# A change to a kernel

A Trainium2 kernel in Tile for eight cores. Each change is traced through the code before it is run; then its result is given, and at the end why.

## The inputs

From the reference program:

~~~python
D_MODEL = 1024
BATCH = 1
SEQ = 512
DEPTH = 2
CHUNK = 64
EPS = 1e-6
HEAD_DIM = 64
H_A = D_MODEL // (2 * HEAD_DIM)
A_PREV_CHUNKS = 8
MAX_REL_DIST = 256
H_B = D_MODEL // (2 * HEAD_DIM)
H_B_KV = H_B // 4
B_WINDOW = 128
B_PREV_CHUNKS = B_WINDOW // CHUNK
ATTN_PROJ = 3 * H_A * HEAD_DIM + H_B * HEAD_DIM + 2 * H_B_KV * HEAD_DIM
D_INNER = 2 * D_MODEL
SSM_HEAD_DIM = 64
SSM_HEADS = D_INNER // SSM_HEAD_DIM
SSM_GROUPS = 4
SSM_STATE = 128
SSM_CONV = 4
SSD_CHUNK = 64
SSM_CONV_CH = D_INNER + 2 * SSM_GROUPS * SSM_STATE
SSM_PROJ = D_INNER + SSM_CONV_CH + SSM_HEADS
D_FF = ((8 * D_MODEL // 3 + 127) // 128) * 128
FFN_CONV = 3
kernel_name = "chunk_causal_hybrid_attn_ssd_convffn"
_drawn_inputs = setup_float32
def setup_float32(seed: int = 0) -> dict:
    key = jax.random.key(0)
    ks = jax.random.split(key, 24)
    n_even, n_odd = (DEPTH + 1) // 2, DEPTH // 2
    nrm = lambda k, shape, scale: jax.random.normal(k, shape, jnp.float32) * scale
    dt0 = jnp.exp(jax.random.uniform(ks[15], (n_odd, SSM_HEADS), jnp.float32,
                                     np.log(1e-3), np.log(1e-1)))
    return {
        "x": nrm(ks[0], (BATCH, SEQ, D_MODEL), 1.0),
        "norm_mix": 1.0 + nrm(ks[1], (DEPTH, D_MODEL), 0.05),
        "norm_ffn": 1.0 + nrm(ks[2], (DEPTH, D_MODEL), 0.05),
        "attn_w_in": nrm(ks[3], (n_even, D_MODEL, ATTN_PROJ), D_MODEL ** -0.5),
        "attn_w_out": nrm(ks[4], (n_even, (H_A + H_B) * HEAD_DIM, D_MODEL), ((H_A + H_B) * HEAD_DIM) ** -0.5),
        "relpos_table": nrm(ks[5], (n_even, H_A, 2 * MAX_REL_DIST + 1), 0.2),
        "q_norm_a": 1.0 + nrm(ks[6], (n_even, HEAD_DIM), 0.05),
        "k_norm_a": 1.0 + nrm(ks[7], (n_even, HEAD_DIM), 0.05),
        "q_norm_b": 1.0 + nrm(ks[8], (n_even, HEAD_DIM), 0.05),
        "k_norm_b": 1.0 + nrm(ks[9], (n_even, HEAD_DIM), 0.05),
        "sinks": nrm(ks[10], (n_even, H_B), 0.5),
        "ssm_w_in": nrm(ks[11], (n_odd, D_MODEL, SSM_PROJ), D_MODEL ** -0.5),
        "ssm_conv_w": nrm(ks[12], (n_odd, SSM_CONV, SSM_CONV_CH), SSM_CONV ** -0.5),
        "ssm_conv_b": nrm(ks[13], (n_odd, SSM_CONV_CH), 0.02),
        "ssm_dt_bias": dt0 + jnp.log(-jnp.expm1(-dt0)),
        "ssm_a_log": jnp.log(jax.random.uniform(ks[14], (n_odd, SSM_HEADS), jnp.float32, 1.0, 16.0)),
        "ssm_d": 1.0 + nrm(ks[16], (n_odd, SSM_HEADS), 0.1),
        "ssm_norm": 1.0 + nrm(ks[17], (n_odd, D_INNER), 0.05),
        "ssm_w_out": nrm(ks[18], (n_odd, D_INNER, D_MODEL), D_INNER ** -0.5),
        "ffn_w_in": nrm(ks[19], (DEPTH, D_MODEL, 2 * D_FF), D_MODEL ** -0.5),
        "ffn_conv_w": nrm(ks[20], (DEPTH, FFN_CONV, D_FF), FFN_CONV ** -0.5),
        "ffn_conv_b": nrm(ks[21], (DEPTH, D_FF), 0.02),
        "ffn_w_out": nrm(ks[22], (DEPTH, D_FF, D_MODEL), D_FF ** -0.5),
    }
def setup_float32(seed=0):
    import zlib
    import numpy as np
    out = dict(_drawn_inputs(seed))
    spreads = {}
    factors = {'q_norm_a': 8.0,
     'k_norm_a': 8.0,
     'q_norm_b': 5.695,
     'k_norm_b': 4.854,
     'sinks': 3.01,
     'ssm_conv_b': 2.855,
     'ffn_conv_b': 3.706,
     'relpos_table': 3.413}
    for name, (base, spread) in spreads.items():
        noise = np.random.default_rng([zlib.crc32(name.encode()), seed]).standard_normal(out[name].shape)
        drawn = base * np.exp(spread * noise) if base else spread * noise
        out[name] = __import__('jax').numpy.asarray(drawn.astype(out[name].dtype))
    for name, factor in factors.items():
        out[name] = (out[name] * factor).astype(out[name].dtype)
    return out
def setup_inputs():
    return {k: jnp.asarray(v).astype(jnp.bfloat16) for k, v in setup_float32(0).items()}
~~~

## The kernel

This version passes the check below. Parts that the changes do not touch are left out, as marked.

~~~python
import contextlib
import numpy as np
import ml_dtypes
from concourse import mybir
import concourse.bass as bass
AX = ("core_a", "core_b", "hbm")
F32 = mybir.dt.float32
FR_ = mybir.dt.float32r
BF = mybir.dt.bfloat16
AF = mybir.ActivationFunctionType
OP = mybir.AluOpType
NEG = -1.0e30
EPS = 1e-6
G8 = [list(range(8))]
S = 512
NB = 2
T = S // NB
NT = T // 128
def input_shard_spec():
    return {
        "attn_w_out": (None, None, AX),
        "relpos_table": (None, AX, None),
# ... lines 23 to 41 left out
    triu = np.where(np.arange(128)[None, :] >= kl, 1.0, 0.0).astype(np.float32)
# ... lines 43 to 51 left out
HOP = {"PP": 0.0, "PV": 0.2, "PA": 0.2, "VP": 0.13, "AP": 0.15, "AV": 0.16, "VA": 0.13, "VV": 0.13, "AA": 0.14, "DP": 0.0, "DV": 0.0, "DA": 0.0}
class Planner:
    def __init__(self):
        self.free = dict.fromkeys("PVAGD", 0.0)
        self.rdy, self.who, self.done, self.threads = {}, {}, set(), []
        self.now = 0.0
        self.pool = []
        self.in_turn = lambda t, ins: None
        self.table = "L"
        self.lag = 0.0, 0.0
    def ready(self, deps, eng):
        t = 0.0
        for d in sorted(deps, key=lambda d: isinstance(d, str) and d[0] == "@"):
            if isinstance(d, str):
                if d[0] == "@":
                    t += 1.28 if d[1] != self.table else 0.0
                    continue
                if d not in self.done:
                    return None
                t = max(t, self.rdy.get(d, 0.0))
                continue
            n = d.tensor.name
            if n not in self.rdy:
                return None
            t = max(t, self.rdy[n] + (HOP.get(self.who.get(n, "") + eng, 0.13)))
        return t
    def issue(self, eng, dur, reads, writes):
        t = max([self.free[eng], self.now] + [self.ready([r], eng) or 0.0 for r in reads])
        self.free[eng] = t + dur
        for w in writes:
            self.rdy[w.tensor.name] = t + dur
            self.who[w.tensor.name] = eng
        return t + dur
    def spawn(self, gen, prio, lag=None):
        if lag is None:
            lag = self.lag
        if not isinstance(lag, tuple):
            lag = lag, 0.0
        th = [gen, prio, self.now, None, lag]
        self.lag, old = lag, self.lag
        th[3] = next(gen, None)
        self.lag = old
        if th[3] is not None:
            self.threads.append(th)
# ... lines 96 to 116 left out
class Engine:
    def __init__(self, plan, eng, key):
        self._plan, self._eng, self._key = plan, eng, key
    def __getattr__(self, name):
# ... lines 121 to 161 left out
def kernel(tc, ins, outs):
    nc = tc.nc
    out = outs[0]
    SP = nc.sync
    plan = Planner()
    PE, V, A, GP = (Engine(plan, e, k) for e, k in ((nc.tensor, "P"), (nc.vector, "V"), (nc.scalar, "A"), (nc.gpsimd, "G")))
    spawn = plan.spawn
# ... lines 169 to 177 left out
    ext_d = nc.dram_tensor("ext_d", [640], BF)
    nc.scalar.preload_act_table_set("natural_log_exp_and_others")
    st = contextlib.ExitStack()
    with st:
        W = st.enter_context(tc.sbuf_pool(name="wts", bufs=1))
        ps = st.enter_context(tc.psum_pool(name="ps", bufs=8))
        wk = st.enter_context(tc.sbuf_pool(name="wk", bufs=2))
        ET = mybir.EngineType
        st.enter_context(tc.manual_schedule(engines={ET.PE, ET.Activation, ET.DVE}))
        def pt(shape, dt=F32, name="ps"):
            return ps.tile(shape, dt, tag="ps", name=name)
        def mm(o, l, r, start, stop, **kw):
            return PE.matmul(o, l, r, start=start, stop=stop, **kw)
        xin = wk.tile([128, 4, 1024], BF, name="xin", tag="big", bufs=3)
        xsrc = ins["x"][0].rearrange("(t p) d -> p t d", p=128)
        identt = W.tile([128, 128], BF, name="identt")
        bo = W.tile([128, 256], BF, name="bo")
        cb = W.tile([128, 896], BF, name="cb")
        PRa = W.tile([16, 128], BF, name="PRa")
        PRq = W.tile([2, 128], BF, name="PRq")
        PRb = W.tile([20, 128], BF, name="PRb")
        PRc = W.tile([3, 128], BF, name="PRc")
        PRg = W.tile([16, 128], BF, name="PRg")
        wa = W.tile([128, 8, 384], BF, name="wa")
        awi = ins["attn_w_in"]
        cf = W.tile([128, 129], F32, name="cf")
        nc.scalar.dma_start(out=identt[:], in_=id_d[:, :])
        nc.gpsimd.dma_start(out=PRa[0:8, :], in_=ins["norm_mix"][0].rearrange("(k p) -> k p", p=128))
        ext = W.tile([1, 640], BF, name="ext")
# ... lines 207 to 210 left out
        bk = [W.tile([128, 256], BF, name=f"bk{j}") for j in range(2)]
        tab = ins["relpos_table"][0, 0:1, 129:385]
        nc.gpsimd.dma_start(out=bk[0][:], in_=bass.AP(tab.tensor, tab.offset, [[1, 128], [1, 256]]))
        snk = W.tile([1, 2], BF, name="snk")
# ... lines 215 to 217 left out
        slp = W.tile([1, 1], F32, name="slp")
# ... lines 219 to 228 left out
        FR = W.tile([6, 354], BF, name="FR")
        wf = [W.tile([128, 8, 736], BF, name=f"wf{l}") for l in range(2)]
        w2 = [W.tile([128, 8, 3, 128], BF, name=f"w2{l}") for l in range(2)]
        qn = W.tile([128, 2, S], FR_, name="qn")
        zc = W.tile([128, 1], F32, name="zc")
        onesf = W.tile([1, 128], F32, name="onesf")
        epsc = W.tile([128, 1], F32, name="epsc")
        onec = W.tile([128, 1], F32, name="onec")
        mhalf = W.tile([128, 1], F32, name="mhalf")
        gbuf = W.tile([119, 3, S + 2], BF, name="gbuf")
        dgF = [W.tile([119, 3, 3, 118], BF, name=f"dgF{l}") for l in range(2)]
        xbuf = W.tile([128, 4, S + 3], BF, name="xbuf")
# ... lines 241 to 247 left out
        onesr = W.tile([128, 128], FR_, name="onesr")
# ... lines 249 to 253 left out
        xo = W.tile([128, 4, 128], BF, name="xo")
# ... lines 255 to 258 left out
        wo = W.tile([128, 8, 128], BF, name="wo")
# ... lines 260 to 263 left out
        def load(out_, in_, chain):
            d = SP.dma_start(out=out_, in_=in_)
            if chain:
                if len(slow) >= 2:
                    tc.add_manual_dep(d.ins, slow[-2], mybir.DependencyInfo(mybir.DependencyClass.Sync, mybir.DependencyReason.DATA), reason="few loads in flight")
                slow.append(d.ins.name)
        def load_ffn(l, kp, rp):
            for k0 in range(0, 8, kp):
                for j in range(2):
                    load(wf[l][:, k0:k0 + kp, j * 352:(j + 1) * 352],
                         fin_[l, k0 * 128:(k0 + kp) * 128, bass.ds(pid * 352 + j * 2816, 352)].rearrange("(k p) c -> p k c", p=128), l)
            src = fwo[l].rearrange("(r q) c -> r q c", r=8)
            for r0 in range(0, 8, rp):
                load(w2[l][:117, r0:r0 + rp], src[r0:r0 + rp, 0:351, :].rearrange("r (p m) c -> p r m c", m=3), l)
            load(w2[l][117:118, :, 0, :], src[:, 351:352, :].rearrange("r p c -> p r c"), l)
# ... lines 279 to 293 left out
        ws = W.tile([128, 8, 772], BF, name="ws")
# ... lines 295 to 301 left out
        hr = W.tile([1, 3, 4], BF, name="hr")
        for j, nm in enumerate(("ssm_dt_bias", "ssm_a_log", "ssm_d")):
            nc.gpsimd.dma_start(out=hr[:, j, :], in_=ins[nm][0:1, :])
        wso = W.tile([128, 16, 128], BF, name="wso")
# ... lines 306 to 309 left out
        arel, maskb, triu, gtm = cb[:, 128:384], cb[:, 384:640], cb[:, 640:768], cb[:, 768:896]
        blk, ones = bo[:, 0:128], bo[:, 128:256]
        identf = cf[:, 0:128]
        def rsq(o_, i_, scale):
            A.activation(o_, i_, AF.Ln, bias=epsc[0:o_.shape[0]], scale=scale)
            A.activation(o_, o_, AF.Exp, scale=-0.5)
        wr = [wk.tile([128, 8, 128], FR_, name="wr", tag="gat", bufs=4) for _ in range(3)]
        xT = [wk.tile([128, 8, T], FR_, name="xT", tag="big", bufs=3) for _ in range(2)]
        prm = W.tile([128, 2], F32, name="prm")
        gT = W.tile([128, 8], F32, name="gT")
        prb = W.tile([128, 20], F32, name="prb")
        prc = W.tile([128, 3], F32, name="prc")
        prg = W.tile([128, 16], F32, name="prg")
        hw = W.tile([128, 2], F32, name="hw")
        wq = W.tile([128, 1], F32, name="wq")
        wkk = prm[:, 1:2]
        ssx = W.tile([128, 4], F32, name="ssx")
        mcol = [W.tile([128, NT], F32, name=f"mcol{b}") for b in range(NB)]
        rcol = [W.tile([128, NT], F32, name=f"rcol{b}") for b in range(NB)]
        identr = W.tile([128, 128], FR_, name="identr")
        def transposes(t, pX, h):
            for k in range(4 * h, 4 * h + 4):
                PE.transpose(pX[:, k, :], xin[:, t, k * 128:(k + 1) * 128], ident)
        def evac(eng, t, pX, h):
            dst = xT[t // 2][:, 4 * h:4 * h + 4, t % 2 * 128:t % 2 * 128 + 128]
            src = pX[:, 4 * h:4 * h + 4, :]
            if eng is V:
                V.tensor_copy(dst, src)
            else:
                A.activation(dst, src, AF.Copy)
        def xsquares(t):
            junk = wk.tile([128, 1024], BF, name="junk", tag="f2", bufs=4)
            A.activation(junk[:], xin[:, t, :], AF.Square, accum_out=ssx[:, t:t + 1])
        def xcols(b):
            c = slice(b * NT, (b + 1) * NT)
            yield after("V", ssx)
            V.tensor_scalar(out=mcol[b][:], in0=ssx[:, c], scalar1=1.0 / 1024, scalar2=EPS, op0=OP.mult, op1=OP.add)
            done.add(f"m{b}")
            yield after("A", mcol[b])
            A.activation(rcol[b][:], mcol[b][:], AF.Ln)
            A.activation(rcol[b][:], rcol[b][:], AF.Exp, scale=-0.5)
            done.add(f"rc{b}")
        def at(t, *tiles):
            for tl in tiles:
                plan.rdy[tl[:].tensor.name] = t
                plan.who[tl[:].tensor.name] = "D"
        def foldw(j, h, a=False):
            if a:
                for k in range(4 * h, 4 * h + 4):
                    A.activation(wr[j][:, k, :], wa[:, k, j * 128:(j + 1) * 128], AF.Copy, scale=gT[:, k:k + 1])
                return
            V.tensor_tensor(out=wr[j][:, 4 * h:4 * h + 4], in0=wa[:, 4 * h:4 * h + 4, j * 128:(j + 1) * 128], in1=gT[:, 4 * h:4 * h + 4].unsqueeze(2).to_broadcast([128, 4, 128]), op=OP.mult)
        def filler(n):
            pw = pt([128, 128])
            for _ in range(n):
                mm(pw[:], ident, ident, True, True)
        def warm(n):
            pw = pt([128, 128])
            for _ in range(n):
                mm(pw[:], ident, ident, True, True)
# ... lines 370 to 405 left out
        x0 = W.tile([128, S], F32, name="x0")
        kn = W.tile([128, S], FR_, name="kn")
        vT = W.tile([128, 4, 128], BF, name="vT")
        xres1 = W.tile([128, S], F32, name="xres1")
        ss = W.tile([128, 3], F32, name="ss")
        sinkc, nsink = ss[:, 0:1], ss[:, 2:3]
        nslope = W.tile([128, 1], F32, name="nslope")
        bB = W.tile([128, 256], BF, name="bB")
        fw = W.tile([118, 3, 6], F32, name="fw")
        state = W.tile([128, 4, 64], F32, name="state")
        dgS = W.tile([128, 4, 4, 128], BF, name="dgS")
        dgD = W.tile([128, 2, 128], BF, name="dgD")
        hb = W.tile([128, 3, 4], F32, name="hb")
        def prep_bias():
            pP2 = pt([128, 4])
            mm(pP2[:, 0:1], ones[0:1, :], snk[:, 0:1], True, True)
            mm(pP2[:, 1:2], onesf[:], slp[:], True, True)
            V.tensor_copy(ss[:, 0:2], pP2[:, 0:2])
            V.tensor_scalar(out=nsink, in0=pP2[:, 0:1], scalar1=-1.0, scalar2=None, op0=OP.mult)
            V.tensor_scalar(out=nslope[:], in0=ss[:, 1:2], scalar1=-1.0, scalar2=None, op0=OP.mult)
            V.scalar_tensor_tensor(out=bB[:], in0=arel, scalar=nslope[:], in1=maskb, op0=OP.mult, op1=OP.add)
        def prep_x0():
            yield after("P", xo)
            pX = pt([128, 4, 128], BF)
            for t in range(4):
                PE.transpose(pX[:, t, :], xo[:, t, :], ident)
            yield after("A", pX)
            A.activation(x0[:], pX[:].rearrange("p a b -> p (a b)"), AF.Copy)
        def dgf(l):
            for m in range(3):
                for tap in range(3):
                    c = 3 * l + tap
                    if l or m == 0:
                        yield after("A", fw)
                        A.activation(dgF[l][0:118, m, tap, :], ident[0:118, 0:118], AF.Copy, scale=fw[:, m, c:c + 1])
                        continue
                    yield after("G", fw)
                    GP.tensor_scalar(out=dgF[l][0:118, m, tap, :], in0=ident[0:118, 0:118], scalar1=fw[:, m, c:c + 1], scalar2=None, op0=OP.mult)
            done.add(f"dgF{l}")
        def prep_cols():
            pf = pt([128, 3, 6], BF)
            for m in range(3):
                PE.transpose(pf[0:118, m, :], FR[:, m:m + 352:3], ident[0:6, 0:6])
            yield after("V", pf)
            V.tensor_copy(fw[:], pf[0:118])
            yield after("P", PRc)
            pc = pt([128, 4], BF)
            PE.transpose(pc[:, 0:3], PRc[:], ident[0:3, 0:3])
            yield after("V", pc)
            V.tensor_copy(prc[:], pc[:, 0:3])
            done.add("cols")
        def diagonals():
            yield after("P", PRb)
            pb = pt([128, 20], BF)
            PE.transpose(pb[:], PRb[:], ident[0:20, 0:20])
            yield after("V", pb)
            V.tensor_copy(prb[:], pb[:])
            for m in (2, 3, 0, 1):
                for tap in range(4):
                    yield after("V", prb)
                    col = 2 * tap + m if m < 2 else 4 * m + tap
                    V.tensor_scalar(out=dgS[:, m, tap, :], in0=ident, scalar1=prb[:, col:col + 1], scalar2=None, op0=OP.mult)
            done.add("dgS")
        def prep_ssm():
# ... lines 470 to 477 left out
            for t in range(2):
                for u in range(2):
                    P = slice(64 * u, 64 * u + 64)
                    yield after("V", hb)
                    V.tensor_scalar(out=dgD[P, t, :], in0=ident[P], scalar1=hb[P, 2, 2 * t + u:2 * t + u + 1], scalar2=None, op0=OP.mult)
        gmix, gffn = prc[:, 0:1], [prc[:, 1:2], prc[:, 2:3]]
        done = plan.done
        def after(eng, *deps):
            return eng, deps
        def in_turn(t, ins):
            if plan.pool:
                tc.add_manual_dep(ins, plan.pool[-1][1].name, mybir.DependencyInfo(mybir.DependencyClass.NoSync, mybir.DependencyReason.DATA), reason="order of the plan")
            plan.pool.append((t, ins))
        def collect(dst, src, stream):
            ready = max(plan.ready([s], "G") for s in src[:1])
            held = [i for t, i in plan.pool if t <= ready - 2.0]
            if held:
                tc.hold_ready_signals(G8, held[-1], stream=stream)
            with tc.collective(replica_groups=G8, shared_outs=list(dst), sems=len(dst), stream=stream) as cc:
                incs = [cc.remote_dma_broadcast_einops(d, s, remote_sem=r, repeat="R p f -> S p R f") for d, s, r in zip(dst, src, cc.sems)]
                for d, r, inc in zip(dst, cc.sems, incs):
                    cc.wait_inc(r, inc, acquire=[d])
            for trig in cc.triggers:
                in_turn(max(ready, plan.free["G"]), trig.ins)
            for d, s in zip(dst, src):
                print("COLL", d.tensor.name, round(max(plan.ready([s], "G"), plan.free["G"]), 2))
                cols = int(np.prod(s.shape[1:])) * (2 if s.dtype == F32 else 1)
                t = max(plan.ready([s], "G"), plan.free["G"])
                plan.free["G"] = t + 0.15
                t = max(t + 0.5, plan.free["D"])
                plan.free["D"] = t + 0.0057 * cols
                plan.rdy[d.tensor.name] = t + 0.7 + 0.0057 * cols
                plan.who[d.tensor.name] = "D"
        def attn_core(b):
            t0 = b * T
# ... lines 513 to 515 left out
            sqk = [wk.tile([128, T], BF, name=f"sqk{m}", tag="sqk", bufs=4) for m in range(2)]
            dgm = wk.tile([128, NT, 128], FR_, name="dg")
            rqk = [wk.tile([128, T], F32, name=f"rqk{m}", tag="rqk", bufs=4) for m in range(2)]
            ms_ = slice(b * NT, (b + 1) * NT)
            def diag():
                yield after("E", f"m{b}")
                for i in range(NT):
                    yield after("V", mcol[b], identt)
                    V.tensor_scalar(out=dgm[:, i, :], in0=ident, scalar1=mcol[b][:, i:i + 1], scalar2=EPS, op0=OP.mult, op1=OP.mult)
                done.add(f"dg{b}")
            def norm(m):
# ... lines 527 to 534 left out
                A.activation(rqk[m][:], pms[:], AF.Ln)
                A.activation(rqk[m][:], rqk[m][:], AF.Exp, scale=-0.5)
                done.add(f"e{m}{b}")
                for h, P in enumerate((slice(0, 64), slice(64, 128))) if m == 0 else ():
                    yield after("V", rqk[m], qn)
                    V.scalar_tensor_tensor(out=qn[P, h, tsl], in0=pqk[0][P, :], scalar=wq[P], in1=rqk[0][P, :], op0=OP.mult, op1=OP.mult)
# ... lines 541 to 544 left out
            def values():
                pv = pt([128, NT, 128])
                for i in range(NT):
                  for k0 in (0, 4):
                    yield after("P", wr[2], xT[b], "wr2")
                    for k in range(k0, k0 + 4):
                        mm(pv[:, i, :], xT[b][:, k, i * 128:(i + 1) * 128], wr[2][:, k, :], k == 0, k == 7)
                yield after("E", f"rc{b}")
                yield after("V", pv, rcol[b])
                V.tensor_tensor(out=vT[:, b * NT:(b + 1) * NT, :], in0=pv[:], in1=rcol[b][:].unsqueeze(2).to_broadcast([128, NT, 128]), op=OP.mult)
                done.add(f"v{b}")
# ... lines 556 to 570 left out
            def unit(h, i):
# ... lines 572 to 576 left out
                for j in range(j0, i + 1):
                    D = i - j
# ... lines 579 to 582 left out
                ng = wk.tile([128, 1], F32, name="ng", bufs=4)
# ... lines 584 to 587 left out
                den = wk.tile([128, 2], F32, name="den", bufs=4)
                pq = wk.tile([128, 512], BF, name="pqe", tag="gm", bufs=4)
# ... lines 590 to 603 left out
                pk[h, i] = wk.tile([128, 4, 128], BF, name="pk", tag="ce", bufs=4)
# ... lines 605 to 610 left out
            def outs_of(h, po):
# ... lines 612 to 618 left out
                P = slice(64 * h, 64 * h + 64)
# ... lines 620 to 629 left out
            ob = wk.tile([128, T], BF, name="ob")
# ... lines 631 to 633 left out
            oall = wk.tile([128, 8, T], BF, name="oall", tag="gat", bufs=4)
# ... lines 635 to 638 left out
        def attn_out(b, oall):
            yield after("E", "cols")
            yield after("A", x0)
            pg = scaled(b, x0, gffn[0])
            yield after("P", oall)
            p = pt([128, T])
            for r in range(8):
                if r == 4:
                    yield after("P")
                mm(p[:], wo[:, r, :], oall[:, r, :], r == 0, r == 7)
            return (yield from residual(b, p, pg, x0, xres1, gffn[0], gmix))
        def scaled(b, prev, g):
            tsl = slice(b * T, (b + 1) * T)
            t = wk.tile([128, T], F32, name=f"pg{b}", bufs=1)
            A.activation(t[:], prev[:, tsl], AF.Copy, scale=g)
            return t
        def residual(b, psum, pg, prev, nxt, g, gnext):
            tsl = slice(b * T, (b + 1) * T)
            xf = wk.tile([128, T], BF, name="xf")
            rank[b][0] = -1
            yield after("V", psum)
            V.scalar_tensor_tensor(out=xf[:], in0=psum[:], scalar=g, in1=pg[:], op0=OP.mult, op1=OP.add)
            V.tensor_tensor(out=nxt[:, tsl], in0=psum[:], in1=prev[:, tsl], op=OP.add)
            yield after("A", nxt)
            sq = wk.tile([128, T], BF, name="sq")
            A.activation(sq[:], nxt[:, tsl], AF.Square)
            xg = wk.tile([128, 8, T], BF, name="xg", tag="gat", bufs=4)
            xs = wk.tile([128, 8, NT], F32, name="xs")
            xq = wk.tile([128, NT], F32, name="xq")
            def squares():
                yield after("P", sq)
                pq = pt([128, NT])
                for i in range(NT):
                    mm(pq[:, i:i + 1], sq[:, i * 128:(i + 1) * 128], ones[:, 0:1], True, True)
                yield after("V", pq)
                V.tensor_scalar(out=xq[:], in0=pq[:], scalar1=1.0 / 1024, scalar2=EPS / 8, op0=OP.mult, op1=OP.add)
                collect([xg[:], xs[:]], [xf[:], xq[:]], f"b{b}")
                done.add(f"x{1 if nxt is xres1 and gnext is gmix else 0}{b}")
            spawn(squares(), [-2, b])
            pgn = None
            if gnext is not None:
                yield after("A", nxt)
                pgn = scaled(b, nxt, gnext)
            rank[b][0] = 1
            return xg, xs, pgn
        def rstd(xs, out_):
            yield after("V", xs)
            ms = wk.tile([128, NT], F32, name="ms")
            V.tensor_reduce(out=ms[:], in_=xs[:].rearrange("p r t -> p t r"), axis=mybir.AxisListType.X, op=OP.add)
            yield after("G", ms)
            rsc = wk.tile([128, NT], F32, name="rsc")
            GP.tensor_tensor(out=rsc[:], in0=ms[:], in1=mhalf[:].to_broadcast([128, NT]), op=OP.pow)
            out_["c"] = rsc
            yield after("V", rsc)
            dg = wk.tile([128, NT, 128], FR_, name="dg")
# ... lines 694 to 698 left out
            out_["r"] = wk.tile([128, T], F32, name="rs")
            A.activation(out_["r"][:], pr[:], AF.Copy)
            done.add(out_["key"])
        def ffn_in(l, b, xg):
            t0 = b * T
            key = f"f{l}{b}"
            xg, xs, pg = xg
            xv = xg
            R = {"key": key + "rs"}
            spawn(rstd(xs, R), [-2, b])
            yield after("P", xg, wf[l])
            bk_ = {}
            def proj(dst, base):
                for k in range(8):
                    if k % 4 == 0:
                        yield after("P")
                    mm(dst, wf[l][:, k, base:base + 352:3], xv[:, k, :], k == 0, k == 7)
            def conv(d, m):
                for tap in range(3):
                    n = 118 if tap else 119
                    mm(d, dgF[l][0:n, m, tap, :], gbuf[0:n, m, t0 + tap:t0 + tap + T], tap == 0, tap == 2)
            def tail(m0, n, act):
                yield after("E", key + "rs", f"{key}g{m0}", f"f{l}0h{m0}" if b else f"f{l - 1}1h{m0}" if l else "kv0")
                rb = R["r"][0:118].unsqueeze(1).to_broadcast([118, n, T])
                yield after("V", R["r"], bk_["g", m0][0])
                V.tensor_tensor(out=gbuf[0:118, m0:m0 + n, 2 + t0:2 + t0 + T], in0=bk_["g", m0][1], in1=rb, op=OP.mult)
                tg = plan.rdy[gbuf[:].tensor.name]
                done.add(f"{key}h{m0}")
                yield after("E", f"dgF{l}")
                yield after("P", gbuf, dgF[l])
                pc = pt([118, n, T])
                for m in range(m0, m0 + n):
                    conv(pc[:, m - m0, :], m)
                yield after("E", f"{key}u{m0}")
                up = wk.tile([118, n, T], BF, name=f"up{m0}")
                yield after("V", bk_["u", m0][0])
                V.tensor_tensor(out=up[:], in0=bk_["u", m0][1], in1=rb, op=OP.mult)
                e = wk.tile([118, 2, T], BF, name="e", tag="e", bufs=2)
                yield after("A", pc, "@S")
                A.activation(e[:, 0:n], pc[:], AF.Silu)
                yield after("V", e)
                V.tensor_tensor(out=act, in0=e[:, 0:n], in1=up[:], op=OP.mult)
                dst = wk.tile([118, 8, n * T], BF, name="aB" if m0 else "aA", tag="aB" if m0 else "big", bufs=2 if m0 else 3)
                acts.append(dst)
                done.add(f"{key}a{m0}")
            acts = []
            actA = wk.tile([118, 2, T], BF, name="actA")
            actB = wk.tile([118, 1, T], BF, name="actB")
            spawn(tail(0, 2, actA[:]), [0, b])
            spawn(tail(2, 1, actB[:]), [0, b])
            for m0, n in ((0, 2), (2, 1)):
                for kind in "gu":
                    t = bk_.get(("g", 2), (None,))[0] if m0 else None
                    if t is None:
                        t = pt([118, 2, T])
                    for m in range(m0, m0 + n):
                        c = (m - m0) if m0 == 0 else (0 if kind == "g" else 1)
                        yield from proj(t[:, c, :], m if kind == "g" else 352 + m)
                    bk_[kind, m0] = (t, t[:, 0:n, :] if m0 == 0 or kind == "g" else t[:, 1:2, :])
                    done.add(f"{key}{kind}{m0}")
            yield after("E", key + "a0", key + "a2")
            if acts[0].shape[2] != 2 * T:
                acts.reverse()
            collect([a[:] for a in acts], [actA[:].rearrange("p m t -> p (m t)"), actB[:].rearrange("p m t -> p (m t)")], f"b{b}")
            return acts + [pg]
        def ffn_out(b, act, prev, nxt, g):
            aA, aB, pg = act
            p = None
            for m in range(3):
                yield after("P", aA if m < 2 else aB)
                p = p or pt([128, T])
                for r in range(8):
                    if r == 4:
                        yield after("P")
                    rhs = aA[:, r, m * T:(m + 1) * T] if m < 2 else aB[:, r, :]
                    n = 117 if m else 118
                    mm(p[:], w2[0][0:n, r, m, :], rhs[0:n], r + m == 0, r == 7 and m == 2)
            return (yield from residual(b, p, pg, prev, nxt, g, gffn[1]))
        def ssm_core(b, xg):
            t0 = b * T
            key = f"s{b}"
            xg, xs, pg = xg
            xv = xg
            R = {"key": key + "rs"}
# ... lines 783 to 790 left out
            D = {}
            def steps():
# ... lines 793 to 795 left out
                u = wk.tile([128, NT, 4], F32, name="u")
# ... lines 797 to 800 left out
                na = wk.tile([128, NT, 4], F32, name="na")
# ... lines 802 to 806 left out
                dt = wk.tile([128, NT, 4], F32, name="dt")
                V.scalar_tensor_tensor(out=dt[:], in0=u[:], scalar=0.0, in1=na[:], op0=OP.max, op1=OP.add)
                yield after("V", dt)
                dA = wk.tile([128, NT, 4], F32, name="dA")
                V.tensor_tensor(out=dA[:], in0=dt[:], in1=hb[:, 1, :].unsqueeze(1).to_broadcast([128, NT, 4]), op=OP.mult)
                yield after("V", dA)
                dAb = wk.tile([128, NT, 4], BF, name="dAb")
                V.tensor_copy(dAb[:], dA[:])
                D["dt"] = dt
                Rm = {}
                for c in range(NT):
                    Rm[c] = wk.tile([128, 4, 128], BF, name="R")
                    for h in range(4):
                        (GP if c else V).tensor_scalar(out=Rm[c][:, h, :], in0=triu, scalar1=dA[:, c, h:h + 1], scalar2=None, op0=OP.mult)
                    yield after("V")
                D["wx"] = wx = wk.tile([128, NT, 4], F32, name="wx")
                def exps(*jobs):
                    for o_, i_ in jobs:
                        yield after("A", i_, "@L")
                        A.activation(o_, i_, AF.Exp)
                for c in range(NT):
                    Rf = Rm[c][:].rearrange("p h l -> p (h l)")
                    yield after("P", dAb, Rm[c])
                    jobs = []
                    if c == 0:
                        pw = pt([128, NT, 4])
                        mm(pw[:].rearrange("p c h -> p (c h)"), gtm, dAb[:].rearrange("p c h -> p (c h)"), True, True)
                        jobs.append((wx[:], pw[:]))
                    pseg = pt([128, 4, 128])
                    mm(pseg[:].rearrange("p h l -> p (h l)"), gtm, Rf, True, True)
                    D["dec", c] = wk.tile([128, 4, 128], BF, name="dec")
                    jobs.append((D["dec", c][:], pseg[:]))
                    if b * NT + c > 0:
                        pac = pt([128, 4, 128])
                        mm(pac[:].rearrange("p h l -> p (h l)"), ones, Rf, True, True)
                        D["eb", c] = wk.tile([128, 4, 128], BF, name="eb")
                        D["ebl", c] = wk.tile([128, 4], F32, name="ebl")
                        jobs += [(D["eb", c][:], pac[:]), (D["ebl", c][:], pac[:, :, 127])]
                    yield from exps(*jobs)
                    done.add(f"{key}dec{c}")
            xa = wk.tile([128, 4, T], BF, name="xa")
            def conv(h, bank):
                yield after("E", key + "rs", f"{key}x{h}", f"s0c{h}" if b else "kv0")
                rb2 = R["r"][:].unsqueeze(1).to_broadcast([128, 2, T])
                yield after("V", R["r"], bank)
                V.tensor_tensor(out=xbuf[:, 2 * h:2 * h + 2, 3 + t0:3 + t0 + T], in0=bank[:], in1=rb2, op=OP.mult)
                done.add(f"{key}c{h}")
                yield after("E", "dgS")
                yield after("P", xbuf, dgS)
                cv = pt([128, 2, T])
                for m in (2 * h, 2 * h + 1):
                    yield after("P", xbuf, dgS)
                    for tap in range(4):
                        mm(cv[:, m % 2, :], dgS[:, m, tap, :], xbuf[:, m, t0 + tap:t0 + tap + T], tap == 0, tap == 3)
                yield after("E", *[f"{key}dec{c}" for c in range(NT)])
                for m in (2 * h, 2 * h + 1):
                    yield after("A", cv, prb, "@S")
                    A.activation(xa[:, m, :], cv[:, m % 2, :], AF.Silu, bias=prb[:, 16 + m:17 + m])
                done.add(f"{key}xa{h}")
            def proj(dst, c0):
                for k in range(8):
                    if k % 4 == 0:
                        yield after("P")
                    mm(dst, ws[:, k, c0:c0 + 128], xv[:, k, :], k == 0, k == 7)
            def zgate(bz):
                yield after("E", key + "z", key + "rs")
                rb2 = R["r"][:].unsqueeze(1).to_broadcast([128, 2, T])
                z = wk.tile([128, 2, T], F32, name="z", tag="f2", bufs=4)
                yield after("V", bz)
                V.tensor_tensor(out=z[:], in0=bz[:], in1=rb2, op=OP.mult)
                D["sz"] = sz = wk.tile([128, 2, T], F32, name="sz")
                yield after("A", z, "@S")
                A.activation(sz[:], z[:], AF.Silu)
                done.add(key + "sz")
            def chunk(c):
# ... lines 882 to 888 left out
                cbm = wk.tile([128, 128], BF, name="cbm")
                V.tensor_tensor(out=cbm[:], in0=pcb[:], in1=triu, op=OP.mult)
                yield after("V", cbm, D["dec", c])
                Gm = wk.tile([128, 4, 128], BF, name="Gm", tag="gm", bufs=4)
                V.tensor_tensor(out=Gm[:], in0=D["dec", c][:], in1=cbm[:].unsqueeze(1).to_broadcast([128, 4, 128]), op=OP.mult)
                if cc > 0:
                    ce = wk.tile([128, 4, 128], BF, name="ce", tag="ce", bufs=4)
# ... lines 896 to 903 left out
                xd = wk.tile([128, 4, 64], BF, name="xd")
                V.tensor_tensor(out=xd[:], in0=pT[:, 0:2, :].rearrange("p a (h q) -> p (a h) q", h=2), in1=D["dt"][:, c, :].unsqueeze(2).to_broadcast([128, 4, 64]), op=OP.mult)
                bt = wk.tile([128, 128], BF, name="bt")
                A.activation(bt[:], pT[:, 2, :], AF.Copy)
                xw = None
                if cc < 3:
                    yield after("V", xd, D["wx"])
                    xw = wk.tile([128, 4, 64], BF, name="xw")
                    V.tensor_tensor(out=xw[:], in0=xd[:], in1=D["wx"][:, c, :].unsqueeze(2).to_broadcast([128, 4, 64]), op=OP.mult)
                sbf = None
                if cc > 0:
                    yield after("E", f"st{cc - 1}")
                    yield after("A", state)
                    sbf = wk.tile([128, 4, 64], BF, name="sbf")
# ... lines 918 to 942 left out
                yb = wk.tile([128, 2, 128], BF, name="yb")
                V.tensor_tensor(out=yb[:], in0=py[:], in1=D["sz"][:, :, cs], op=OP.mult)
                yc = wk.tile([128, 8, 2, 128], BF, name="yc", tag="gat" if b else "aB", bufs=4 if b else 2)
                yield after("A", yb)
                ysq = wk.tile([128, 2, 128], BF, name="ysq")
# ... lines 948 to 953 left out
                yq = wk.tile([128, 1], F32, name="yq")
                V.tensor_scalar(out=yq[:], in0=pq[:], scalar1=1.0 / 512, scalar2=EPS / 2, op0=OP.mult, op1=OP.add)
                ys = wk.tile([128, 8, 1], F32, name="ys")
                collect([yc[:].rearrange("p r m t -> p r (m t)"), ys[:]], [yb[:].rearrange("p m t -> p (m t)"), yq[:]], f"y{c}")
                ycs[c] = yc, ys
                done.add(f"{key}y{c}")
# ... lines 960 to 963 left out
            for i in range(2):
                yield from proj(bx1[:, i, :], 512 + 128 * i)
            done.add(key + "x1")
            bx0 = pt([128, 2, T])
            spawn(conv(0, bx0), [0, b])
            for i in range(2):
                yield from proj(bx0[:, i, :], 256 + 128 * i)
            done.add(key + "x0")
            bz = pt([128, 2, T])
            spawn(zgate(bz), [0, b])
            for i in range(2):
                yield from proj(bz[:, i, :], 128 * i)
            done.add(key + "z")
            for c in range(NT):
                spawn(chunk(c), [0, b])
            yield after("E", key + "y0", key + "y1")
            return ycs, pg
        def ssm_out(b, y):
            ycs, pg = y
            po = pt([128, T])
            def piece(i):
                yc, ys = ycs[i]
                yield after("V", ys)
                sq = wk.tile([128, 4], F32, name="sq4")
                V.tensor_tensor(out=sq[:], in0=ys[:, 0::2, 0], in1=ys[:, 1::2, 0], op=OP.add)
                yield after("G", sq)
                rg = wk.tile([128, 4], F32, name="rg")
                GP.tensor_tensor(out=rg[:], in0=sq[:], in1=mhalf[:].to_broadcast([128, 4]), op=OP.pow)
                yield after("E", "wso")
                yield after("P", yc, wso)
                pg = pt([128, 4, 128])
                for g in range(4):
                    for q in range(4):
                        mm(pg[:, g, :], yc[:, 2 * g + q // 2, q % 2, :], wso[:, 4 * g + q, :], q == 0, q == 3)
                sg = wk.tile([128, 4, 128], FR_, name="sg", tag="f2", bufs=4)
                for g in range(4):
                    yield after("A", rg, pg)
                    A.activation(sg[:, g, :], pg[:, g, :], AF.Copy, scale=rg[:, g:g + 1])
                yield after("P", sg)
                for g in range(4):
                    mm(po[:, i * 128:(i + 1) * 128], sg[:, g, :], identr[:], g == 0, g == 3)
                done.add(f"w{b}{i}")
            for i in range(NT):
                spawn(piece(i), [0, b])
            yield after("E", *[f"w{b}{i}" for i in range(NT)])
            return (yield from residual(b, po, pg, x0, xres1, gffn[1], None))
        def final(b, act):
            aA, aB, _ = act
            t0 = b * T
            fo = [wk.tile([128, 128], BF, name=f"fo{i}") for i in range(NT)]
            fa = wk.tile([128, NT, 8, 128], BF, name="fa", tag="gat", bufs=4)
            fall = [fa[:, i] for i in range(NT)]
            p = [pt([128, 128]) for _ in range(NT)]
            for i in range(NT):
                yield after("P")
                mm(p[i][:], xres1[:, t0 + i * 128:t0 + (i + 1) * 128], identf, True, False)
            for i in range(NT):
                for m in range(3):
                    q0 = i * 128
                    yield after("P", aA if m < 2 else aB)
                    for r in range(8):
                        lhs = aA[:, r, m * T + q0:m * T + q0 + 128] if m < 2 else aB[:, r, q0:q0 + 128]
                        n = 117 if m else 118
                        mm(p[i][:], lhs[0:n], w2[1][0:n, r, m, :], False, r == 7 and m == 2)
            for i in range(NT):
                yield after("V", p[i])
                V.tensor_copy(fo[i][:], p[i][:])
            collect(fall, [f[:] for f in fo], f"b{b}")
            for i in range(NT):
                SP.dma_start(out=out[0, t0 + i * 128:t0 + (i + 1) * 128, :].rearrange("p (r f) -> p r f", r=8), in_=fall[i])
        rank = {b: [1, 0, b] for b in range(NB)}
        def block(b):
            rank[b][1] = 0
            oall = yield from attn_core(b)
            rank[b][1] = 1
            xg = yield from attn_out(b, oall)
            rank[b][1] = 4
            act = yield from ffn_in(0, b, xg)
            rank[b][1] = 2
            xg = yield from ffn_out(b, act, xres1, x0, gmix)
            rank[b][1] = 5
            yall = yield from ssm_core(b, xg)
            rank[b][1] = 3
            xg = yield from ssm_out(b, yall)
            rank[b][1] = 6
            act = yield from ffn_in(1, b, xg)
            rank[b][1] = 9
            yield from final(b, act)
        def first():
            spawn(xcols(0), [-2])
# ... lines 1054 to 1065 left out
        def third():
            yield after("E", "dg0")
            at(9.2, wa)
            for h in range(2):
                yield after("V", wa)
                foldw(2, h)
            done.add("wr2")
        def second():
            def square(t):
                yield after("E", "e10")
                yield after("A", f"x{t}")
                xsquares(t)
                done.add(f"sqx{t}")
            def turn(t, eng, k):
                px = pt([128, 8, 128], BF)
                for h in range(2):
                    yield after("P", f"x{t}")
                    transposes(t, px, h)
                    yield after(k, px)
                    evac(eng, t, px, h)
                done.add(f"xe{t}")
# ... lines 1087 to 1119 left out
        def late():
            for k0 in range(0, 16, 4):
                for k in range(k0, k0 + 4):
                    yield after("V", wso, prg)
                    V.tensor_scalar(out=wso[:, k, :], in0=wso[:, k, :], scalar1=prg[:, k:k + 1], scalar2=None, op0=OP.mult)
            done.add("wso")
            yield from dgf(1)
        done.update(("x2", "x3", "xT0"))
        plan.rdy["x2"], plan.rdy["x3"] = 11.8, 12.6
        plan.filler = filler
# ... lines 1130 to 1137 left out
~~~

## The check

Each version is built for the chip and then run in the instruction-level simulator with its race detector on. The run must end, and the outputs must be finite and agree with the reference within bounds. A version can fail by a data race, a semaphore race, a deadlock, NaN or inf, wrong values, a read of memory that it has not written, or a refusal by the build. The simulator fills memory that was never written with NaN and refuses most reads of bytes that still belong to an earlier tile. Tile gives a tile its slot at its first write; tiles of one tag take their slots in the order in which the code first writes them, while other ready work may be reordered; a deadlock over slots is found when the kernel is built. The race detector takes semaphore waits and drains, with what follows from them, as order. Queue order serves between TensorE's matmuls and transposes, except in the row-tile case below; on another engine it does not order a compute instruction's write after an earlier compute instruction's read, whatever the distance. It also counts as data races, when nothing orders them, two engines on one PSUM bank and 32-partition quadrant, reads included; two matmuls from different row tiles of one tiling mode into one bank and quadrant; and two Pool instructions in which different Q7 cores both read or both write the same 16 partitions, the cores being counted from each operand's start partition. A wait on an engine's compute instruction covers its earlier compute instructions. Most reads of SBUF or PSUM bytes last written under another tensor's name are refused, padding included.

## Change 1, to the kernel above

~~~diff
--- before.py
+++ after.py
@@ -717,7 +717,7 @@
                 for tap in range(3):
                     n = 118 if tap else 119
                     mm(d, dgF[l][0:n, m, tap, :], gbuf[0:n, m, t0 + tap:t0 + tap + T], tap == 0, tap == 2)
-            def tail(m0, n, act):
+            def tail(m0, n):
                 yield after("E", key + "rs", f"{key}g{m0}", f"f{l}0h{m0}" if b else f"f{l - 1}1h{m0}" if l else "kv0")
                 rb = R["r"][0:118].unsqueeze(1).to_broadcast([118, n, T])
                 yield after("V", R["r"], bk_["g", m0][0])
@@ -729,48 +729,45 @@
                 pc = pt([118, n, T])
                 for m in range(m0, m0 + n):
                     conv(pc[:, m - m0, :], m)
-                yield after("E", f"{key}u{m0}")
-                up = wk.tile([118, n, T], BF, name=f"up{m0}")
-                yield after("V", bk_["u", m0][0])
-                V.tensor_tensor(out=up[:], in0=bk_["u", m0][1], in1=rb, op=OP.mult)
                 e = wk.tile([118, 2, T], BF, name="e", tag="e", bufs=2)
                 yield after("A", pc, "@S")
                 A.activation(e[:, 0:n], pc[:], AF.Silu)
+                for m in range(m0, m0 + n):
+                    spawn(product(m, e[:, m - m0], e), [-1, b])
+            def product(m, e_, e):
+                yield after("E", f"{key}u{m}")
+                up = wk.tile([118, T], BF, name="up", bufs=3)
+                yield after("V", bk_["u", m][0])
+                V.tensor_tensor(out=up[:], in0=bk_["u", m][1], in1=R["r"][0:118], op=OP.mult)
                 yield after("V", e)
-                V.tensor_tensor(out=act, in0=e[:, 0:n], in1=up[:], op=OP.mult)
-                dst = wk.tile([118, 8, n * T], BF, name="aB" if m0 else "aA", tag="aB" if m0 else "big", bufs=2 if m0 else 3)
-                acts.append(dst)
-                done.add(f"{key}a{m0}")
-            acts = []
-            actA = wk.tile([118, 2, T], BF, name="actA")
-            actB = wk.tile([118, 1, T], BF, name="actB")
-            spawn(tail(0, 2, actA[:]), [0, b])
-            spawn(tail(2, 1, actB[:]), [0, b])
-            for m0, n in ((0, 2), (2, 1)):
-                for kind in "gu":
-                    t = bk_.get(("g", 2), (None,))[0] if m0 else None
-                    if t is None:
-                        t = pt([118, 2, T])
-                    for m in range(m0, m0 + n):
-                        c = (m - m0) if m0 == 0 else (0 if kind == "g" else 1)
-                        yield from proj(t[:, c, :], m if kind == "g" else 352 + m)
-                    bk_[kind, m0] = (t, t[:, 0:n, :] if m0 == 0 or kind == "g" else t[:, 1:2, :])
-                    done.add(f"{key}{kind}{m0}")
-            yield after("E", key + "a0", key + "a2")
-            if acts[0].shape[2] != 2 * T:
-                acts.reverse()
-            collect([a[:] for a in acts], [actA[:].rearrange("p m t -> p (m t)"), actB[:].rearrange("p m t -> p (m t)")], f"b{b}")
-            return acts + [pg]
+                V.tensor_tensor(out=act[m][:], in0=e_, in1=up[:], op=OP.mult)
+                done.add(f"{key}a{m}")
+            act = [wk.tile([118, T], BF, name=f"act{m}") for m in range(3)]
+            spawn(tail(0, 2), [0, b])
+            spawn(tail(2, 1), [0, b])
+            t0_, t1_, t2_ = [pt([118, 2, T]) for _ in range(3)]
+            bk_["g", 0] = t0_, t0_[:]
+            bk_["g", 2] = t1_, t1_[:, 0:1, :]
+            for kind, m, t, c, ev in (("g", 0, t0_, 0, None), ("g", 1, t0_, 1, "g0"), ("g", 2, t1_, 0, "g2"), ("u", 0, t2_, 0, "u0"), ("u", 1, t2_, 1, "u1"), ("u", 2, t1_, 1, "u2")):
+                yield from proj(t[:, c, :], m if kind == "g" else 352 + m)
+                if kind == "u":
+                    bk_["u", m] = t, t[:, c, :]
+                if ev:
+                    done.add(key + ev)
+            yield after("E", *[f"{key}a{m}" for m in range(3)])
+            dst = [wk.tile([118, 8, T], BF, name=f"a{m}", tag="aB" if m == 2 else "am", bufs=2 if m == 2 else 4) for m in range(3)]
+            collect([a[:] for a in dst], [a[:] for a in act], f"b{b}")
+            return dst, pg
         def ffn_out(b, act, prev, nxt, g):
-            aA, aB, pg = act
+            aT, pg = act
             p = None
             for m in range(3):
-                yield after("P", aA if m < 2 else aB)
+                yield after("P", aT[m])
                 p = p or pt([128, T])
                 for r in range(8):
                     if r == 4:
                         yield after("P")
-                    rhs = aA[:, r, m * T:(m + 1) * T] if m < 2 else aB[:, r, :]
+                    rhs = aT[m][:, r, :]
                     n = 117 if m else 118
                     mm(p[:], w2[0][0:n, r, m, :], rhs[0:n], r + m == 0, r == 7 and m == 2)
             return (yield from residual(b, p, pg, prev, nxt, g, gffn[1]))
@@ -817,8 +814,11 @@
                 for c in range(NT):
                     Rm[c] = wk.tile([128, 4, 128], BF, name="R")
                     for h in range(4):
-                        (GP if c else V).tensor_scalar(out=Rm[c][:, h, :], in0=triu, scalar1=dA[:, c, h:h + 1], scalar2=None, op0=OP.mult)
-                    yield after("V")
+                        if c:
+                            A.activation(Rm[c][:, h, :], triu, AF.Copy, scale=dA[:, c, h:h + 1])
+                        else:
+                            V.tensor_scalar(out=Rm[c][:, h, :], in0=triu, scalar1=dA[:, c, h:h + 1], scalar2=None, op0=OP.mult)
+                    yield after("A", dA)
                 D["wx"] = wx = wk.tile([128, NT, 4], F32, name="wx")
                 def exps(*jobs):
                     for o_, i_ in jobs:
@@ -997,18 +997,21 @@
                         mm(pg[:, g, :], yc[:, 2 * g + q // 2, q % 2, :], wso[:, 4 * g + q, :], q == 0, q == 3)
                 sg = wk.tile([128, 4, 128], FR_, name="sg", tag="f2", bufs=4)
                 for g in range(4):
-                    yield after("A", rg, pg)
-                    A.activation(sg[:, g, :], pg[:, g, :], AF.Copy, scale=rg[:, g:g + 1])
+                    yield after("V" if g % 2 else "A", rg, pg)
+                    if g % 2:
+                        V.tensor_scalar(out=sg[:, g, :], in0=pg[:, g, :], scalar1=rg[:, g:g + 1], scalar2=None, op0=OP.mult)
+                    else:
+                        A.activation(sg[:, g, :], pg[:, g, :], AF.Copy, scale=rg[:, g:g + 1])
                 yield after("P", sg)
                 for g in range(4):
                     mm(po[:, i * 128:(i + 1) * 128], sg[:, g, :], identr[:], g == 0, g == 3)
                 done.add(f"w{b}{i}")
             for i in range(NT):
-                spawn(piece(i), [0, b])
+                spawn(piece(i), [-1, b])
             yield after("E", *[f"w{b}{i}" for i in range(NT)])
             return (yield from residual(b, po, pg, x0, xres1, gffn[1], None))
         def final(b, act):
-            aA, aB, _ = act
+            aT, _ = act
             t0 = b * T
             fo = [wk.tile([128, 128], BF, name=f"fo{i}") for i in range(NT)]
             fa = wk.tile([128, NT, 8, 128], BF, name="fa", tag="gat", bufs=4)
@@ -1020,9 +1023,9 @@
             for i in range(NT):
                 for m in range(3):
                     q0 = i * 128
-                    yield after("P", aA if m < 2 else aB)
+                    yield after("P", aT[m])
                     for r in range(8):
-                        lhs = aA[:, r, m * T + q0:m * T + q0 + 128] if m < 2 else aB[:, r, q0:q0 + 128]
+                        lhs = aT[m][:, r, q0:q0 + 128]
                         n = 117 if m else 118
                         mm(p[i][:], lhs[0:n], w2[1][0:n, r, m, :], False, r == 7 and m == 2)
             for i in range(NT):
~~~

### Trace

**1. Hunks in order.**
- `ffn_in`: `tail` loses its `up`, its multiply and its `dst`. A new `product(m, e_, e)` is spawned per m. `up` becomes `[118, T]` with `bufs=3`, and `act0..act2` replace `actA`/`actB`.
- The three PSUM tiles are created together: `t0_` (g0, g1), `t1_` (g2, u2) and `t2_` (u0, u1).
- The gathered tiles become three `[118, 8, T]` tiles. m=0 and m=1 use a new tag `"am"` with `bufs=4`, and m=2 stays in `"aB"`. Tag `"big"` loses `aA`. The collective now has three outputs.
- `ffn_out` and `final`: `aT[m]` replaces slices of `aA`/`aB`.
- `steps`: `Rm[1]` moves from Pool to `A.activation`.
- `piece`: odd g of `sg` moves to `V.tensor_scalar`, with priority -1.

**2. PSUM of the projections.** Does a product read a bank that PE is still filling? The order is g0, g1, g2, u0, u1, u2. `done.add(key + "u0")` follows the eighth matmul of u0. Product 0 then reads `t2_[:, 0, :]` on Vector while PE may go on to `t2_[:, 1, :]`. Both belong to one tile in one bank, and Tile orders same-bank accesses of two engines within a tensor. The first u1 matmul has start=True, which by the Trainium skill's PSUM page clears written-bits over the bank and not data. u0 is already complete, so nothing is added to it later. For `t1_`, g2 is complete before u2 starts, as in the old code. Each slice is 256 fp32 and the tile is 2048 bytes, exactly one bank. No fault here.

**3. Names and closures.** `spawn(product(m, e[:, m - m0], e), ...)` passes m, the slice and the tile as arguments, so late binding does no harm. For tail(0, 2), m is 0 and 1 with slices 0 and 1. For tail(2, 1), m is 2 with slice 0. `bk_["u", m]` is set before `done.add(key + "u…")`, and the product waits on that key. `R["r"]` exists because the tail waited on `key + "rs"`. `act[m]` is assigned before the tails and their products are spawned. All of these close.

**4. Slots of `e` and `up`.** Could they deadlock? `e` has two slots: tail 0 takes one and tail 2 the other. They are released by products 0 and 1, and by product 2. `up` has three slots for three products; its only readers are the multiplies right after, on the same engine, and each `up` dies there. The next layer's `e` is written after that layer's projections, which need the gathered results of these products. No cycle shows among the printed lines.

**5. Gather and consumers.** `dst[m]` is `[118, 8, 256]` and the source `act[m]` is `[118, 256]`, which matches `"R p f -> S p R f"` as the flattened `actB` did. `collect` passes three `cc.sems` for three pairs. `rhs = aT[m][:, r, :]` is 256 columns, and `lhs = aT[m][:, r, q0:q0 + 128]` covers q0 = 0 and 128. Rows are 117 for m = 0 and 1 and 118 for m = 2, as before. `return dst, pg` unpacks as `aT, pg` and `aT, _`. Values agree.

**6. Engine moves.** `A.activation(Rm[c][:, h, :], triu, AF.Copy, scale=dA[:, c, h:h + 1])` takes a `[128, 1]` fp32 scale from SBUF, which is legal. `yield after("A", dA)` comes between c=0 and c=1, and Tile supplies the wait for `dA`. For `sg`, Vector reads one PSUM input and writes SBUF with an fp32 `[P, 1]` scalar, which is legal. ScalarE and VectorE alternate reads of `pg`'s bank, and the same-bank tracking within one tensor serializes them. No race.

**7. SBUF space, `wts` pool.** The new tag adds slots without removing any, because `"big"` is still sized by `xin` (4·1024·2 = 8192) and `xT` (8·256·4 = 8192). Does it fit? Printed `W` tiles in bytes per partition, without padding:
- identt 256, bo 512, cb 1792, PR* 1280, wa 6144, cf 516, ext 1280, bk 1024, FR 708: 13512.
- wf 2·11776 = 23552, w2 2·6144 = 12288, qn 4096, onesf 512, gbuf 3084, dgF 4248, xbuf 4120: 51900, running 65412.
- onesr 512, xo 1024, wo 2048, ws 12352, wso 4096, identr 512: 20544, running 85956.
- x0, kn, xres1 6144, vT 1024, bB 512, state 1024, dgS 4096, dgD 512: 13312, running 99268.
- Small columns: about 440. Total about 99708.

**8. SBUF space, `wk` pool, after the change.**
- big 24576, gat 4·4096 = 16384, f2 4·2048 = 8192, aB 2·4096 = 8192, am 4·4096 = 16384: 73728.
- sqk 2048, rqk 4096, dg 2048, gm 4096, ce 4096: 16384, running 90112.
- ob 1024, pg0/pg1 2048, xf 1024, sq 1024, rs 2048, up 1536, e 2048, act 3072: 13824, running 103936.
- R, dec, eb 6144, xa 4096, sz 4096: 14336, running 118272.
- cbm 512, xd 1024, bt 512, xw 1024, sbf 1024, yb 1024, ysq 1024, fo 1024: 7168, running 125440.
- Small statistics tiles: about 744. Total about 126184.

**9. Compare.** The sum is 99708 + 126184 = 225892 bytes. The Trainium skill's SBUF page gives 224 KiB active less 16 KiB of descriptor scratch, about 208 KiB = 212992 bytes. The excess is about 12900 bytes before any tile in the left-out lines is counted. The old version used 16384 bytes less for `am` and 1536 more for `up` (3072 against 1536): 211044 bytes, under the limit by about 1,800. That agrees with a version that passes. Left-out lines can only add to both sums. If they hold more than about 1,800 bytes, the usable amount must be above about 208 KiB, and this leaves some doubt.

**10. Weighing.** Steps 2 to 6 close: bank order comes from Tile, values and shapes agree, and operands are legal. Step 9 stands. Four new 4096-byte slots enter pools that already filled nearly all of SBUF, and the emptied use of `"big"` returns nothing because its slots keep their size and count. Such a shortage is met at allocation, before any run. The forecast is a refusal by the build for lack of space.

Verdict before the run: the build refuses it (chance of passing: 32 in 100).

### Result

The version was refused by the build.

~~~text
ValueError: Not enough space for pool "wk" with 123.75 kb per partition, max_allocated=0 in MemoryType.SB. There was 109.875 kb per partition left
Pool allocated at kernel.py:212
~~~

## Trying a fix

Steps 8 and 9 found it: tag "am", `bufs=4` at 4096 bytes, adds 16 KiB while "big" keeps its size. Pool "wk" asks for 123.75 KiB with 109.875 KiB left, 13.875 KiB too much. Both halves fit one 8192-byte "big" slot, as `aA` did.

~~~diff
--- before.py
+++ after.py
@@ -756,6 +756,8 @@
                     done.add(key + ev)
             yield after("E", *[f"{key}a{m}" for m in range(3)])
-            dst = [wk.tile([118, 8, T], BF, name=f"a{m}", tag="aB" if m == 2 else "am", bufs=2 if m == 2 else 4) for m in range(3)]
-            collect([a[:] for a in dst], [a[:] for a in act], f"b{b}")
+            aA = wk.tile([118, 2, 8, T], BF, name="aA", tag="big", bufs=3)
+            aB = wk.tile([118, 8, T], BF, name="aB", tag="aB", bufs=2)
+            dst = [aA[:, 0], aA[:, 1], aB[:]]
+            collect(dst, [a[:] for a in act], f"b{b}")
             return dst, pg
         def ffn_out(b, act, prev, nxt, g):
~~~

Dropping "am" brings the pool to 107.75 KiB, 2.125 KiB under the space left. `aA` takes one "big" slot per gather as before, and `final` already gathers into slices of one tile `fa`. The three outputs stay separate, each half contiguous in its partition. What remains is what the space error may have hidden: `e` is held until the later u projections finish, with two slots for both blocks, and three semaphores per collective. A slot deadlock is the main doubt. Chance of passing: 77 in 100.

The patched version passed the check.

The run confirms that the pool now fits and that the doubt about slots of `e` and the three semaphores brought no refusal; the patched version was not run on a chip. The patch cures the fault for the check and keeps the split gather of three outputs. It gives up separate slots: the halves for m = 0 and 1 are released together, and they share the three "big" slots with `xin` and `xT`.

## Why change 1 failed

A tag reserves `bufs` slots of its largest tile, so a use that leaves returns nothing while `xin` and `xT` fill the slots; the rule comes from the builder, the limit from the message. Before the change `aA` cost no space of its own, because it shared `tag="big"`. The new tag "am" adds four slots of 4096 bytes, 16384 in all. With `up` 1536 bytes smaller, growth is 14848, so the earlier kernel fitted by 640 bytes.

On a chip. The build refuses this version, so no program exists and nothing reaches a chip.

The trace in hindsight. The forecast was right, by the real cause. Step 9 decided it: its sum for `wk`, 126184 bytes, is 536 below the message's 126720, and its excess of "about 12900" stands against 14208 reported, an undercount as it warned.

Step 5 is false: "Rows are 117 for m = 0 and 1 and 118 for m = 2". The line `n = 117 if m else 118` gives 118 for m = 0 and 117 for m = 1 and 2. This did not affect the verdict.

The doubt in step 9 about left-out lines and a larger limit is settled by the message's figure for the space left. Step 4 rested partly on left-out lines ("among the printed lines"). It also counted one block only: both values of `b` share the slots of `e` and `up`, and `yield after("V", e)` stands between the write of `up` and its read, so "right after" is not assured. Its sentence that the next layer's `e` "is written after that layer's projections" is too broad: `tail` waits only for its g projections, so `e` may be written before the u projections. The patched version leaves these tiles as they were and was built, so no cycle over their slots arose in it.

To carry over. When a change moves tiles out of a shared tag into a new one, add the new tag's full `bufs` times size, and credit the old tag only if its largest tile or slot count falls.
